# A change to a kernel

A Trainium2 kernel in raw Bass. Each change is traced through the code before it is run; then its result is given, and at the end why.

## The inputs

From the reference program:

~~~python
D_MODEL = 1024
BATCH = 1
SEQ = 256
DEPTH = 2
CTX_LEN = 256
GRID_W = 64
N_BRANCH = 3
BRANCH_W = D_MODEL // 2
RET_HEADS = 4
RET_DK = BRANCH_W // RET_HEADS
DIFF_HEADS = 4
DIFF_DV = BRANCH_W // DIFF_HEADS
DIFF_DQK = DIFF_DV // 2
MLP_GROUPS = 4
MLP_GW = BRANCH_W // MLP_GROUPS
CHUNK = 128
RET_CHUNK = 128
Q_BLOCK = 128
ROPE_BASE = 10000.0
EPS = 1e-6
KV_SIZES = (BRANCH_W, BRANCH_W, BRANCH_W, BRANCH_W)
REST_SIZES = (BRANCH_W,) * 7 + (N_BRANCH * D_MODEL,)
IN_SIZES = KV_SIZES + REST_SIZES
KV_COLS = 4 * BRANCH_W
IN_COLS = KV_COLS + 7 * BRANCH_W + N_BRANCH * D_MODEL
HEAD_DIM = 64
SB_HEADS = 8
FOX_HEADS = 8
DSA_HEADS = 8
DSA_KV_HEADS = 2
DSA_GROUP = DSA_HEADS // DSA_KV_HEADS
IDX_HEADS = 4
IDX_DIM = 64
BRANCH_WIDTH = SB_HEADS * HEAD_DIM
D_FF = 4 * D_MODEL
ROPE_THETA = 500000.0
ROT_DIM = HEAD_DIM // 4
TOPK_MAX = 256
NORM_EPS = 1e-6
COL_TOTAL = sum(COL_SIZES)
COL_SPLITS = tuple(sum(COL_SIZES[:i + 1]) for i in range(len(COL_SIZES) - 1))
def setup_inputs(seed=0):
    out = dict(first_inputs(seed))
    for name, value in second_inputs(seed + 1).items():
        if name != "x":
            out[name + "_2"] = value
    return out
def setup_inputs(seed=0):
    import zlib
    import numpy as np
    out = dict(_drawn_inputs(seed))
    spreads = {}
    factors = {'diff_lambda_k': 4.013, 'g_mix_2': 2.68, 'g_final_2': 2.712}
    for name, (base, spread) in spreads.items():
        noise = np.random.default_rng([zlib.crc32(name.encode()), seed]).standard_normal(out[name].shape)
        drawn = base * np.exp(spread * noise) if base else spread * noise
        out[name] = jnp.asarray(drawn.astype(out[name].dtype))
    for name, factor in factors.items():
        out[name] = (out[name] * factor).astype(out[name].dtype)
    return out
~~~

## The kernel

This version passes the check below. Parts that the changes do not touch are left out, as marked.

~~~python
import math
from contextlib import ExitStack, contextmanager
import numpy as np
import concourse.bass as bass
from concourse import mybir
F32, F32R, BF16, I32 = mybir.dt.float32, mybir.dt.float32r, mybir.dt.bfloat16, mybir.dt.int32
ACT, ALU, AX = mybir.ActivationFunctionType, mybir.AluOpType, mybir.AxisListType
P = 128
D = 1024
S = 256
TT = S // P
KT = D // P
CH = 512
SLAB_K = 2
MODZ, MODW, MODN = 8, 3, 256
SLOTS = 4
DEPTH = 2
W = 512
# ... lines 19 to 33 left out
RK, RV, DKc, DV, RQ, RG, DQ, DG, MU, MV, MG = (i * W for i in range(11))
# ... lines 35 to 37 left out
    def __call__(self, sem, n=1):
# ... lines 39 to 53 left out
def constants():
    p = np.arange(P)
    tok = np.arange(S, dtype=np.float32)
    rows, cols = (np.arange(S) // 64).astype(np.float32), (np.arange(S) % 64).astype(np.float32)
# ... lines 58 to 61 left out
        both = np.stack([np.cos(ang), np.sin(ang)], axis=1).astype(np.float32)
# ... lines 63 to 73 left out
    parts = dict(
        ident=np.eye(P, dtype=np.float32), pick=pick.reshape(P, -1), rope_r=angles(DK1), rope_d=angles(DH), reach=reach,
# ... lines 76 to 89 left out
def packs(inp, parts, half):
# ... lines 91 to 98 left out
    return dict(cond=cond, small=np.concatenate(small, axis=1), stage=np.concatenate(stage, axis=1),
                const=np.concatenate(list(parts.values()), axis=1), pos=by_part(inp["positions_2"][0]))
def build(nc, g, out):
    sizes = {k: v.shape[1] for k, v in constants()[0].items()}
    place = {"at": (nc.sbuf_base + 31) // 32 * 32}
    def sb_at(name, shape, dt, offset):
        return nc.alloc_sbuf_tensor_at(name, shape, dt, offset=offset)
    def sb(name, shape, dt=F32):
# ... lines 107 to 111 left out
    with ExitStack() as ctx:
        def sem(name):
            return ctx.enter_context(nc.semaphore(name))
        raw = sb("raw", [P, SLOTS, SLAB_K, CH])
        whi = sb("whi", [P, SLOTS, SLAB_K, CH], F32R)
        wlo = sb("wlo", [P, SLOTS, SLAB_K, CH], F32R)
# ... lines 118 to 124 left out
        dist_parts = [[sb_at("dist0", [P, 3, TT * S], F32, zb + 32768)],
                      [sb_at(f"dist1_{n}", [P, 2 - n, TT * S], F32, zb + at) for n, at in enumerate((16384, 38912))]]
        dists = [[part[:, a] for part in parts for a in range(part.shape[1])] for parts in dist_parts]
        wsins = [sb_at(f"wsin{n}", [P, 4, P], F32, zb + at) for n, at in enumerate((40960, 20480))]
        gate_row = sb_at("gate_row", [P, D], F32, zb + 32768)
        frelu = sb_at("frelu", [P, TT, CH], F32, zb)
        gfin = sb_at("gfin", [P, D], F32, zb + 24576)
        hparts = sb("hparts", [P, 2, KT, S], F32R)
        hhi, hlo = hparts[:, 0], hparts[:, 1]
        tb = place["at"]
        tT = sb("tT", [P, 4, H1, S])
        rtmp = sb("rtmp", [P, 4, W])
        stage = sb_at("stage", [P, 3 * P + 8 * DH], F32, place["rtmp"])
        dq = stage[:, 3 * P:3 * P + 4 * DH].rearrange("p (a n) -> p a n", a=4)
        dk = stage[:, 3 * P + 4 * DH:].rearrange("p (a n) -> p a n", a=4)
        decay = sb("decay", [P, H1, TT * S])
        hctx = [[sb_at(f"hctx{q}_{n}", [P, 2, S], F32R, zb + (n * 11 * W + at) * 4) for q, at in enumerate((RG, DG))] for n in range(2)]
# ... lines 142 to 147 stand in the diff
        uhi_last = sb_at("uhi_last", [P, 4, S], F32R, tb + 16384)
        ulo_last = sb_at("ulo_last", [P, 4, S], F32R, tb + 20480)
        uhi = sb_at("uhi", [P, 4, S], F32R, tb + 8192)
        ulo = sb_at("ulo", [P, 4, S], F32R, tb + 12288)
        o = sb("o", [P, 3, TT, W])
        junk = sb_at("junk", [P, D], F32, place["o"])
        normed = sb_at("normed", [P, TT, D], F32, place["o"] + D * 4)
# ... lines 155 to 175 left out
        modT = sb("modT", [P, 2, KT, 2])
        wsT = sb("wsT", [P, 4, P])
        const = sb("const", [P, sum(sizes.values())])
# ... lines 179 to 181 left out
        ident, later, every, upto = cst["ident"], cst["later"], cst["every"], cst["upto"]
# ... lines 183 to 230 left out
        assert place["at"] <= nc.sbuf_usable_end, (place["at"], nc.sbuf_usable_end)
        g_banks = ctx.enter_context(nc.psum_tensor("G", [P, 4, CH], F32))
        a_banks = ctx.enter_context(nc.psum_tensor("A", [P, 4, CH], F32))
# ... lines 234 to 239 stand in the diff
        OUT = [A[2], A[3]]
        STATE_BANKS = {0: [A[3], A[1]], 2: [A[2], A[3]]}
        UP = [[G[0], G[1]], [A[0], A[1]]]
# ... lines 243 to 248 left out
        cond_in, consts_in, params_in, ctx_in, x_in = (sem(n) for n in ("cond_in", "consts_in", "params_in", "ctx_in", "x_in"))
        ident_in, stage_in = sem("ident_in"), sem("stage_in")
        tables_in, gains_in, final_in = sem("tables_in"), sem("gains_in"), sem("final_in")
        modz_full = [sem(f"modz_full{i}") for i in range(MODZ)]
        modw_full = [sem(f"modw_full{i}") for i in range(MODW)]
        mod_used, mod_copied = sem("mod_used"), sem("mod_copied")
        gate_ready = sem("gate_ready")
        modw_used, rows_turned, rows_summed = sem("modw_used"), sem("rows_turned"), sem("rows_summed")
# ... lines 257 to 262 stand in the diff
        lg_exp, lg_ready, lam_dot, lam_exp = sem("lg_exp"), sem("lg_ready"), sem("lam_dot"), sem("lam_exp")
        ang_ready, sin_ready = sem("ang_ready"), sem("sin_ready")
        projected, evacuated, out_projected, out_evacuated = (sem(n) for n in (
            "projected", "evacuated", "out_projected", "out_evacuated"))
# ... lines 267 to 270 left out
        rms_ready, norm_ready, h_turned, h_high, h_split = (sem(n) for n in (
            "rms_ready", "norm_ready", "h_turned", "h_high", "h_split"))
# ... lines 273 to 302 left out
        N_FIRST = sizes["ident"] + sizes["pick"]
        LAYER_SLABS = 15 * SLOTS + 12 + 8 + 8 * 8
        slabs = 3 * (17 * SLOTS + 12 + 8) + 4 * SLOTS + DEPTH * LAYER_SLABS
# ... lines 306 to 323 left out
        def _(sp):
            w = Tally(sp)
            def slab(mat, row, col, slot, n=CH):
                sp.wait_ge(lo_ready, w(lo_ready))
                src = mat[bass.ds(row, SLAB_K * P), bass.ds(col, n)].rearrange("(k p) n -> p k n", p=P)
                sp.dma_start(raw[:, slot, :, 0:n], src).then_inc(raw_full[slot], 16)
# ... lines 330 to 336 left out
            def mod_slab():
# ... lines 338 to 341 left out
                src = flat["w_mod"][l * D + q * SLAB_K * P:l * D + (q + 1) * SLAB_K * P, c * CH:(c + 1) * CH]
                src = src.rearrange("(k p) n -> p k n", p=P)
                if i < 4 * SLOTS:
                    if i >= MODZ:
                        sp.wait_ge(mod_used, w(mod_used))
                    sp.dma_start(modz[:, i % MODZ], src).then_inc(modz_full[i % MODZ], 16)
                else:
# ... lines 349 to 354 stand in the diff
            def merge(wb, wo, row_b, row_o):
                for u in range(6):
                    for s in range(2):
                        slab(wb, row_b + (u % 3) * W + s * SLAB_K * P, (u // 3) * CH, 2 * (u % 2) + s)
                for s0 in (0, 2):
                    for n in range(D // CH):
                        for s in range(2):
                            slab(wo, row_o + (s0 + s) * SLAB_K * P, n * CH, 2 * n + s)
            for n, (is_x, l, full) in enumerate(PASSES):
                if full:
# ... lines 365 to 370 stand in the diff
                        chunk(flat["w_in"], l * D, MG + W + c * CH)
                else:
                    with w.loop(4, {lo_ready.name: SLOTS}) as i:
# ... lines 374 to 376 left out
            for l in range(DEPTH):
# ... lines 378 to 393 left out
            for t in range(TT):
                for c in range(D // CH):
                    cols = slice(c * CH, (c + 1) * CH)
                    if c == 0:
                        sp.wait_ge(out_scaled, w(out_scaled))
                    else:
                        sp.wait_ge(out_ready, w(out_ready))
                    sp.dma_start(out[0][t * P:(t + 1) * P, cols], x[:, t, cols]).then_inc(out_stored, 16)
            sp.wait_ge(out_stored, w(out_stored, 16 * TT * (D // CH)))
        @block.gpsimd
        def _(pool):
            w = Tally(pool)
            pool.memset(wlo[:].bitcast(F32), 0.0).then_inc(lo_ready, SLOTS)
            def low_chunk(n):
                for s in range(SLOTS):
# ... lines 409 to 418 stand in the diff
                low_chunks(LAYER_SLABS // SLOTS - 2 - (1 if l == DEPTH - 1 else 0))
        @block.scalar
        def _(act):
            w = Tally(act)
            def link(ins):
                ins.then_inc(act_step, 1)
                act.wait_ge(act_step, w(act_step))
            def split(slot, n=CH):
                act.wait_ge(raw_full[slot], w(raw_full[slot], 16))
                act.activation(whi[:, slot, :, 0:n], raw[:, slot, :, 0:n], ACT.Copy).then_inc(hi_ready, 1)
            def split_chunk_but_last(n=CH, beside=None):
                for s in range(SLOTS - 1):
                    act.wait_ge(weights_used, w(weights_used))
# ... lines 432 to 434 left out
            def evacuate(p, dst, func, scale=None, n=CH, beside=None):
                split_chunk_but_last(n, beside)
                for t in range(TT):
                    act.wait_ge(projected, w(projected))
                    act.activation(dst[t], G[2 * p + t][:, 0:dst[t].shape[-1]], func, scale=1.0 if scale is None else scale[t])\
                       .then_inc(evacuated, 1)
                split(SLOTS - 1, n)
                if beside is not None:
                    beside(SLOTS - 1)
# ... lines 444 to 447 left out
            def late_slab(n, dst, banks, scale=None, func=ACT.Copy):
                c, s = divmod(n, SLOTS)
                if s < SLOTS - 1:
                    act.wait_ge(weights_used, w(weights_used))
# ... lines 452 to 460 left out
            def columns(dst, c):
                return [dst[:, t, bass.ds(c, CH)] for t in range(TT)]
            def norm(src):
# ... lines 464 to 466 left out
                act.activation(rms[:, 0:TT], ss[:, 0:TT], ACT.Sqrt, bias=eps[:], scale=1.0 / D).then_inc(rms_ready, 1)
            def turned_high(scale, shift, banks=HB, quarters=range(4), high=h_pairs[0]):
                for q in quarters:
                    act.wait_ge(h_turned, w(h_turned))
                    for k in range(2 * q, 2 * q + 2):
                        part = banks[q][:, (k % 2) * S:(k % 2 + 1) * S]
                        if shift is None:
                            ins = act.activation(high[q][:, k % 2], part, ACT.Copy, scale=scale(k))
# ... lines 475 to 480 stand in the diff
                            quarters, (h_ctx_pairs if n == 2 else h_pairs)[0])
            def copy_turned(dsts, scales):
                for n, (dst, scale) in enumerate(zip(dsts, scales)):
                    act.wait_ge(turned, w(turned))
                    act.activation(dst, A[n % 4][:, 0:dst.shape[-1]], ACT.Copy, scale=scale).then_inc(turned_copied, 1)
            def split_high(dsts, bank=0):
                for n, dst in enumerate(dsts, bank):
                    act.wait_ge(split_turned, w(split_turned))
                    act.activation(dst, A[n % 4][:], ACT.Copy).then_inc(split_hi, 1)
            def two_kt(buf, n=KT):
                return [buf[:, 2 * q:2 * q + 2, :].rearrange("p k s -> p (k s)") for q in range(n // 2)]
            def square_sum(src, t, n):
# ... lines 493 to 495 left out
                if n == 0:
                    act.activation(dev[:, t:t + 1], part, ACT.Identity, scale=1.0 / D, bias=eps[:]).then_inc(dev_ready, 1)
                else:
                    act.wait_ge(dev_ready, w(dev_ready))
                    act.activation(rms[:, t:t + 1], part, ACT.Sqrt, scale=1.0 / D, bias=dev[:, t:t + 1]).then_inc(rms_ready, 1)
            def branch(u):
                act.wait_ge(weights_used, w(weights_used))
# ... lines 503 to 505 left out
            def close_by_column(ready, edge):
                for n in range(D // CH):
                    act.wait_ge(weights_used, w(weights_used))
# ... lines 509 to 513 left out
            def merge(more, in_first, final=False, beside=None, first=0, edge=None):
# ... lines 515 to 520 left out
                for s in range(SLOTS):
                    if s == 2:
                        split_high(two_kt(hhi)[2:4], 2)
                    act.wait_ge(weights_used, w(weights_used))
                    split(s)
                if final:
                    for c in range(D // CH):
                        act.wait_ge(gate_spread, w(gate_spread))
                        act.activation(gate_row[:, c * CH:(c + 1) * CH], A[c][:], ACT.Copy).then_inc(gate_copied, 1)
                    act.activation(rms[:, 15:16], eps[:], ACT.Sqrt)
                if final:
                    for t in range(TT):
                        for n in range(D // CH):
                            if t == TT - 1:
                                act.wait_ge(weights_used, w(weights_used))
# ... lines 536 to 545 left out
                for n in range(D // CH):
                    act.wait_ge(weights_used, w(weights_used))
                    split(2 * n)
                    for t in range(TT):
                        act.wait_ge(projected, w(projected))
                        act.activation(oproj[:, t, n * CH:(n + 1) * CH], G[2 * n + t][:], ACT.Copy).then_inc(out_evacuated, 1)
                    split(2 * n + 1)
            act.dma_start(cx[:], g["ctx"][0].rearrange("(t p) d -> p t d", p=P)).then_inc(ctx_in, 16)
            act.dma_start(const[:, 0:N_FIRST], g["p_const"][:, 0:N_FIRST]).then_inc(ident_in, 16)
            act.dma_start(small[:], g["p_small"]).then_inc(params_in, 16)
# ... lines 556 to 568 stand in the diff
            for n, (is_x, l, full) in enumerate(PASSES):
                if n == 0:
                    act.wait_ge(ctx_in, w(ctx_in, 16))
                    norm(cx)
                    act.wait_ge(lg_ready, w(lg_ready))
                    act.activation(lgt[:, 2], lgt[:, 1], ACT.Exp, scale=-1.0).then_inc(lg_exp, 1)
# ... lines 575 to 589 stand in the diff
                    for h in heads:
                        if h >= 2:
                            act.wait_ge(decay_built, w(decay_built))
                        if h == 1 and l == 0:
                            act.wait_ge(wsT_ready, w(wsT_ready))
                        act.activation(A[1 - h % 2][:] if l == 0 else e[:, h % 2, 0], dists[l][0], ACT.Exp, scale=lg[:, l, 0, h:h + 1])
                        act.activation(e[:, h % 2, 1], dists[l][1], ACT.Exp, scale=lg[:, l, 1, h:h + 1]).then_inc(decay_exp, 1)
                if is_x:
                    pass_by(0)
# ... lines 599 to 605 stand in the diff
                            ins = act.activation(reachv[:, a, d], lg[:, l, d], ACT.Exp,
                                                 scale=cst["reach"][:, 2 * a + d:2 * a + d + 1])
                    ins.then_inc(reach_ready, 1)
                heads_dst = [((cdkT[:] if a == 2 and not is_x else tT[:, a])[:, 2 * b:2 * b + 2], DH ** -0.5 if a == 3 else 1.0)
                             for a in range(4) for b in range(2)]
                def copy_heads(g):
                    act.wait_ge(turned, w(turned))
                    dst, scale = heads_dst[g]
                    act.activation(dst.rearrange("p h s -> p (h s)"), A[g % 2][:], ACT.Copy, scale=scale).then_inc(turned_copied, 1)
# ... lines 615 to 631 left out
                def copy_ws():
                    act.wait_ge(ws_turned, w(ws_turned))
                    act.activation(wsT[:].rearrange("p a i -> p (a i)"), A[0][:], ACT.Copy).then_inc(wsT_ready, 1)
# ... lines 635 to 638 left out
                if n == 0:
                    copy_ws()
                    act.wait_ge(lg_ready, w(lg_ready))
                    act.wait_ge(tables_in, w(tables_in, 16 * N_TABLE[l]))
# ... lines 643 to 647 left out
                def copy_states():
                    for b, bank in enumerate(STATE_BANKS[n]):
                        act.wait_ge(state_sum, w(state_sum))
                        act.activation(state[:, 2 * b:2 * b + 2].rearrange("p h d n -> p (h d n)"), bank[:], ACT.Copy,
                                       scale=DK1 ** -0.5).then_inc(state_copied, 1)
# ... lines 653 to 688 left out
                for h in range(H1):
                    for i in range(TT):
                        act.wait_ge(diff_max, w(diff_max))
                        for b in range(2):
                            ins = act.activation(e[:, i, b, 0:nk], A[2 * i + b][:, 0:nk], ACT.Exp,
                                                 bias=nmx[:, i, b:b + 1], accum_out=sums[:, i, b:b + 1])
# ... lines 695 to 701 left out
                    for i in range(TT):
                        act.wait_ge(diff_turned, w(diff_turned))
                        act.activation(aT[:, i, 0:nk], A[2 * i][:, 0:nk], ACT.Copy).then_inc(diff_aT, 1)
                    late_slab(late, late_dst, G[2:4])
                    late += 1
                    for t in range(TT):
                        act.wait_ge(diff_out, w(diff_out))
                        act.activation(o[:, 2, t, h * P:(h + 1) * P], G[t][:, 0:P], ACT.Copy).then_inc(diff_read, 1)
# ... lines 710 to 718 left out
                act.activation(rms[:], ss[:], ACT.Sqrt, bias=eps[:], scale=1.0 / P).then_inc(rms_ready, 1)
# ... lines 720 to 738 left out
                def beside_merge(u):
# ... lines 740 to 745 left out
                    if u == 3 and n == 1:
# ... lines 747 to 750 left out
                        act.wait_ge(tables_in, w(tables_in, 16 * N_TABLE[1]))
                    if u == 5 and n == 1:
                        decays((0, 1), 1)
                act.wait_ge(branches_ready, w(branches_ready, 3))
# ... lines 755 to 761 stand in the diff
                    stream_high(n + 1, (0, 1))
                merge(True, True, n == 3, beside_merge, edge=edge)
                if n < 3:
                    act.wait_ge(out_evacuated, w(out_evacuated, 2 * TT))
            act.wait_ge(x_updated, w(x_updated, 3))
            def gained_high(a, l, quarters):
                turned_high(lambda k: gT[:, a, bass.ds(l, 1), k], None, HB_OUT, quarters)
            def layer(l):
# ... lines 770 to 772 left out
                if l == 0:
                    for q in range(4):
                        act.wait_ge(h_turned, w(h_turned))
                        for k in range(2 * q, 2 * q + 2):
                            ins = act.activation(hhi[:, k, P:S], HB[q][:, k % 2 * P:(k % 2 + 1) * P], ACT.Copy,
                                                 scale=gT[:, 0, bass.ds(l, 1), k])
                        ins.then_inc(h_high, 1)
# ... lines 780 to 783 left out
                scale = [rstd[:, t:t + 1] for t in range(TT)]
# ... lines 785 to 787 left out
                def copy_beside(c, s):
                    for n in BESIDE.get((c, s), ()):
                        dst = t2[:, 2 * n:min(2 * n + 2, 25)].rearrange("p b s -> p (b s)")
                        act.wait_ge(turned, w(turned))
                        act.activation(dst, A[turns["n"] % 4][:, 0:dst.shape[-1]], ACT.Copy,
                                       scale=DH ** -0.5 if n // 2 in (0, 2, 4) else 1.0).then_inc(turned_copied, 1)
                        turns["n"] += 1
                for c, col in enumerate(SECOND):
                    evacuate((c + 1) % 2, [z2[:, t, col:col + CH] for t in range(TT)], ACT.Copy, scale,
                             beside=lambda s, c=c: copy_beside(c, s))
# ... lines 798 to 802 left out
                act.activation(fg[:, 1], fg[:, 1], ACT.Exp, scale=-1.0).then_inc(forget_exp, 1)
                act.wait_ge(forget_exp, w(forget_exp))
                act.activation(fg[:, 1], fg[:, 1], ACT.Ln, bias=one[:]).then_inc(forget_log, 1)
                for n in range(LATE_FIRST):
                    late_slab(n, late_dst, G[0:2], scale)
                def copy_weights(j):
                    act.wait_ge(sm_turned, w(sm_turned))
                    act.activation(tmp[:, j % 2, 1], PAIR[j % 2][:, :, 0:3 * P], ACT.Copy).then_inc(sm_copied, 1)
                def softmax(i):
                    bank = PAIR[i % 2]
                    act.wait_ge(sm_max, w(sm_max))
                    for b in range(2):
                        for t, cols in enumerate((slice(0, P), slice(P, 3 * P))):
                            ins = act.activation(bank[:, b, cols], bank[:, b, cols], ACT.Exp,
                                                 bias=nmx[:, 2 * (i % 2) + t, b:b + 1], accum_out=hsum[:, i % 2, t, b:b + 1])
# ... lines 818 to 882 left out
                def step(j):
                    for s in range(SLOTS - 1):
                        act.wait_ge(weights_used, w(weights_used))
# ... lines 886 to 891 left out
                    else:
                        for n, pair in enumerate(UP_PAIRS):
                            act.wait_ge(up_done, w(up_done))
                            act.activation(frelu[:, n].rearrange("p (b s) -> p b s", b=2), pair[:, :, S:2 * S], ACT.Copy)                               .then_inc(up_copied, 1)
                        split(SLOTS - 1)
                        relu_sum()
                    for s in range(SLOTS):
                        act.wait_ge(weights_used, w(weights_used))
# ... lines 900 to 915 left out
                for t in range(TT):
                    for n in range(D // CH):
                        if t == TT - 1:
                            act.wait_ge(weights_used, w(weights_used))
# ... lines 920 to 923 left out
                    act.activation(x[:, t, 0:CH], frelu[:, t], ACT.Copy, scale=rstd[:, t:t + 1]).then_inc(out_scaled, 1)
# ... lines 925 to 927 left out
        def _(dve):
            w = Tally(dve)
            def link(ins):
                ins.then_inc(dve_step, 1)
                dve.wait_ge(dve_step, w(dve_step))
            def norm(src):
                dve.wait_ge(rms_ready, w(rms_ready))
                link(dve.reciprocal(rstd[:, 0:TT], rms[:, 0:TT]))
                for t in range(TT):
                    dve.tensor_scalar(normed[:, t], src[:, t], rstd[:, t:t + 1], None, ALU.mult).then_inc(norm_ready, 1)
            def stream_low(n, quarters):
# ... lines 939 to 944 stand in the diff
                    dve.wait_ge(h_high, w(h_high))
                    parts = [(k, banks[q][:, (k % 2) * S:(k % 2 + 1) * S]) for k in range(2 * q, 2 * q + 2)]
                    if shift is not None:
                        for k, part in parts:
                            ins = dve.tensor_scalar(part, part, scale(k), shift(k), ALU.mult, ALU.add)
                        link(ins)
                        both = banks[q].rearrange("p (k s) -> p k s", k=2)
                        ins = dve.tensor_tensor(low, both, high.bitcast(F32), ALU.subtract)
                    else:
                        for k, part in parts:
                            ins = dve.scalar_tensor_tensor(low[:, k % 2], part, scale(k), high[:, k % 2].bitcast(F32),
                                                           ALU.mult, ALU.subtract)
                    ins.then_inc(h_split, 1)
# ... lines 958 to 1003 left out
            def first_tile(l, b):
                dve.wait_ge(tile_turned, w(tile_turned))
                for q in range(2 * b, 2 * b + 2):
                    parts = [(k, gT[:, 0, bass.ds(l, 1), k], A[b][:, k % 4 * P:(k % 4 + 1) * P]) for k in range(2 * q, 2 * q + 2)]
# ... lines 1008 to 1097 left out
            def decay_rates():
# ... lines 1099 to 1111 left out
                dve.tensor_tensor(lg[:].rearrange("p l d h -> p (l d h)"), t1, acc, ALU.subtract).then_inc(lg_ready, 1)
            def other_constants():
                dve.wait_ge(consts_in, w(consts_in, 16 * N_CONST))
# ... lines 1115 to 1117 left out
                dve.tensor_reduce(lam[:], dq, AX.X, ALU.add).then_inc(lam_dot, 1)
# ... lines 1119 to 1124 left out
            def angles():
# ... lines 1126 to 1140 left out
                dve.tensor_scalar(ang[:, 3], ang[:, 3], -1.0, math.pi / 2, ALU.mult, ALU.add).then_inc(ang_ready, 1)
# ... lines 1142 to 1147 left out
            for n, (is_x, l, full) in enumerate(PASSES):
# ... lines 1149 to 1152 left out
                def decays(heads, l):
                    for h in heads:
                        dve.wait_ge(decay_exp, w(decay_exp))
# ... lines 1156 to 1162 stand in the diff
                    residual(cx)
                if n == 3:
                    decays((1,), l)
# ... lines 1166 to 1195 left out
                if n == 0:
                    dve.wait_ge(tables_in, w(tables_in, 16 * N_TABLE[l]))
# ... lines 1198 to 1356 left out
            def layer(l):
# ... lines 1358 to 1450 left out
                for i in range(PAIRS + 2):
                    bank, own = PAIR[i % 2], tmp[:, i % 2]
                    if i < PAIRS:
                        dve.wait_ge(sb_log, w(sb_log))
                        parts = tmpr[:, i % 2]
# ... lines 1456 to 1547 left out
        def _(pe):
            w = Tally(pe)
            def product(bank, hi, lo, slot, kk, n, first, last):
                pe.matmul(bank, hi, whi[:, slot, kk, 0:n], start=first, stop=False)
                pe.matmul(bank, hi, wlo[:, slot, kk, 0:n], start=False, stop=False)
                return pe.matmul(bank, lo, whi[:, slot, kk, 0:n], start=False, stop=last)
            def slab(banks, hi, lo, s, n=CH, tiles=TT, ready=projected, fresh=False, slot=None, free=None):
                pe.wait_ge(lo_ready, w(lo_ready))
                if fresh:
                    pe.wait_ge(h_split, w(h_split))
                for t in range(tiles):
                    if free is not None:
                        pe.wait_ge(free, w(free))
                    for kk in range(SLAB_K):
                        k = s * SLAB_K + kk
                        cols = slice(t * P, (t + 1) * P)
                        ins = product(banks[t][:, 0:n], hi[s][:, kk, cols], lo[s][:, kk, cols], s if slot is None else slot, kk, n,
                                      k == 0, k == KT - 1)
                    if s == SLOTS - 1:
# ... lines 1567 to 1572 stand in the diff
                        pe.wait_ge(free, w(free, tiles))
                    slab(banks, hi, lo, s, n, tiles, ready, fresh)
            def late_slab(n, banks):
                c, s = divmod(n, SLOTS)
                slab(banks, *h_pairs, s, ready=late_projected, free=late_evacuated if s == 0 and c > 0 else None)
# ... lines 1578 to 1599 left out
            def turn_tokens(src, banks, quarters):
                for q in quarters:
                    for b in range(2):
                        k = 2 * q + b
                        for t in range(TT):
                            ins = pe.transpose(banks[q][:, b * S + t * P:b * S + (t + 1) * P], src[:, t, k * P:(k + 1) * P], ident)
                    ins.then_inc(h_turned, 1)
# ... lines 1607 to 1612 left out
            def turn_second_tile():
                for q in range(4):
# ... lines 1615 to 1618 left out
                    ins.then_inc(h_turned, 1)
# ... lines 1620 to 1713 left out
            def branch(u):
                b = u % 3
                for s in range(2):
                    slot = 2 * (u % 2) + s
                    pe.wait_ge(lo_ready, w(lo_ready))
# ... lines 1719 to 1728 left out
                    if s == 0:
                        ins.then_inc(weights_used, 1)
            def merge(ready, y, gate=None, late_bank=False, first=0, edge=None, turn=None):
# ... lines 1732 to 1762 left out
                for n in range(D // CH):
                    for s in range(2):
                        slab(G[2 * n:2 * n + 2], *h_pairs, 2 + s, ready=ready, slot=2 * n + s)
            pe.wait_ge(lo_ready, w(lo_ready, SLOTS))
            for n, (is_x, l, full) in enumerate(PASSES):
                if n == 0:
                    pe.wait_ge(silu_c, w(silu_c))
                    for c in range(4):
# ... lines 1771 to 1783 stand in the diff
                else:
                    pe.wait_ge(h_split, w(h_split))
                    turn_tokens(normed, HB_EDGE, (3,))
                if n < 3:
                    pe.sem_inc(evacuated, 2 * TT)
                h = h_ctx_pairs if n == 2 else h_pairs
                for c in range(2):
                    if n in (1, 2):
# ... lines 1792 to 1797 stand in the diff
                    for b in range(4):
                        ins = pe.transpose(A[0][:, b * P:(b + 1) * P], wsins[l][:, b], ident)
                    ins.then_inc(ws_turned, 1)
# ... lines 1801 to 1831 left out
                if n == 2:
# ... lines 1833 to 1836 left out
                    for s in range(SLOTS):
# ... lines 1838 to 1842 left out
                        elif s < SLOTS - 1:
# ... lines 1844 to 1848 left out
                            if s == 2:
                                pe.wait_ge(h_split, w(h_split))
# ... lines 1851 to 1854 left out
                elif is_x:
                    for c in range(4):
                        banks = G[2 * (c % 2):2 * (c % 2) + 2]
# ... lines 1858 to 1974 left out
            def layer(l):
# ... lines 1976 to 2029 left out
                def head_scores(i):
                    grp, p = divmod(i, PAIRS)
                    banks = [PAIR[i % 2][:, b] for b in range(2)]
# ... lines 2033 to 2066 left out
                def running_sum(j):
                    bank, parts = PAIR[j % 2], tmpr[:, j % 2]
# ... lines 2069 to 2123 left out
                def up(j, slabs, fresh=False):
                    for s in slabs:
# ... lines 2126 to 2128 left out
                        for f in range(CH // P):
                            part = UP[j][f // 2][:, (f % 2) * S:(f % 2 + 1) * S]
                            cols = slice(f * P, (f + 1) * P)
                            for kk in range(SLAB_K):
                                k = s * SLAB_K + kk
                                high, low = whi[:, s, kk, cols], wlo[:, s, kk, cols]
# ... lines 2135 to 2194 left out
def kernel(**inputs):
# ... lines 2196 to 2198 left out
    parts, dist, head, half = constants()
# ... lines 2200 to 2207 left out
~~~

## The check

Each version is built for the chip and then run in the instruction-level simulator with its race detector on. The run must end, and the outputs must be finite and agree with the reference within bounds. A version can fail by a data race, a semaphore race, a deadlock, NaN or inf, wrong values, a read of memory that it has not written, or a refusal by the build. The simulator fills memory that was never written with NaN and refuses most reads of bytes that still belong to an earlier tile. The race detector takes semaphore waits and drains, with what follows from them, as order. Queue order serves between TensorE's matmuls and transposes, except in the row-tile case below; on another engine it does not order a compute instruction's write after an earlier compute instruction's read, whatever the distance. It also counts as data races, when nothing orders them, two engines on one PSUM bank and 32-partition quadrant, reads included; two matmuls from different row tiles of one tiling mode into one bank and quadrant; and two Pool instructions in which different Q7 cores both read or both write the same 16 partitions, the cores being counted from each operand's start partition. A wait on an engine's compute instruction covers its earlier compute instructions. Most reads of SBUF or PSUM bytes last written under another tensor's name are refused, padding included.

## Change 1, to the kernel above

~~~diff
--- before.py
+++ after.py
@@ -142,6 +142,7 @@
         h_pairs = [[buf[:, 2 * q:2 * q + 2] for q in range(KT // 2)] for buf in (hhi, hlo)]
         h_ctx_pairs = [part + pairs[2:] for part, pairs in zip(([t[:] for t in hctx[0]], [t[:] for t in hctx[1]]), h_pairs)]
         oproj = sb_at("oproj", [P, TT, D], F32, tb + 8192)
+        scaled = sb_at("scaled", [P, 2, S], F32, tb)
         t2 = sb_at("t2", [P, 25, S], F32, tb)
         osplit = sb_at("osplit", [P, 3, 2, 4, S], F32R, tb)
         ohi, olo = osplit[:, :, 0], osplit[:, :, 1]
@@ -234,6 +235,7 @@
         G = [g_banks[:, i] for i in range(4)]
         A = [a_banks[:, i] for i in range(4)]
         HB = [A[2], A[3], G[2], G[3]]
+        FIRST_TURNED = [A[2][:, 0:S], A[1][:, 0:S]]
         HB_EDGE = [A[2], A[3], A[2], A[3]]
         HB_OUT = [A[0], A[1], A[2], A[3]]
         PAIR = [a_banks[:, 0:2], g_banks[:, 2:4]]
@@ -257,6 +259,7 @@
         gate_copied, squared = sem("gate_copied"), sem("squared")
         raw_full = [sem(f"raw_full{i}") for i in range(SLOTS)]
         hi_ready, lo_ready, weights_used = sem("hi_ready"), sem("lo_ready"), sem("weights_used")
+        first_half_low, first_high, first_scaled = sem("first_half_low"), sem("first_high"), sem("first_scaled")
         eps_set = sem("eps_set")
         act_step, dve_step = sem("act_step"), sem("dve_step")
         silu_c = sem("silu_c")
@@ -349,6 +352,12 @@
                     if i >= 4 * SLOTS + MODW:
                         sp.wait_ge(modw_used, w(modw_used))
                     sp.dma_start(modw[:, i % MODW], src).then_inc(modw_full[i % MODW], 16)
+            def first_tables():
+                sp.dma_start(const[:, N_FIRST:], g["p_const"][:, N_FIRST:]).then_inc(consts_in, 16)
+                part, = dist_parts[0]
+                n = part.shape[1] * TT * S
+                sp.dma_start(part[:].rearrange("p a n -> p (a n)"), g["k_dist"][:, 0:n]).then_inc(tables_in, 16)
+                sp.dma_start(wsins[0][:], g["mlp_w_s"][0].rearrange("a i j -> i a j")).then_inc(tables_in, 16)
             sp.dma_start(cT[:].rearrange("p k a -> p (k a)"), g["p_cond"]).then_inc(cond_in, 16)
             for _ in range(4 * SLOTS):
                 mod_slab()
@@ -365,6 +374,8 @@
                     for c, col in enumerate([RK, RQ, DKc, DQ, RV, DV] + LATE):
                         for s in range(SLOTS):
                             slab(flat["w_in"], l * D + s * SLAB_K * P, col, s)
+                            if n == 0 and (c, s) == (1, 0):
+                                first_tables()
                             for _ in range(MOD_BESIDE[n].count(c * SLOTS + s)):
                                 mod_slab()
                     for c in range(3 * D // CH):
@@ -409,10 +420,19 @@
                     pool.wait_ge(hi_ready, w(hi_ready))
                     pool.tensor_tensor(wlo[:, s, :, 0:n], raw[:, s, :, 0:n], whi[:, s, :, 0:n].bitcast(F32), ALU.subtract)\
                         .then_inc(lo_ready, 1)
+            def first_low_chunk():
+                pool.wait_ge(hi_ready, w(hi_ready))
+                for kk in range(SLAB_K):
+                    pool.tensor_tensor(wlo[:, 0, kk], raw[:, 0, kk], whi[:, 0, kk].bitcast(F32), ALU.subtract)\
+                        .then_inc((first_half_low, lo_ready)[kk], 1)
+                for s in range(1, SLOTS):
+                    pool.wait_ge(hi_ready, w(hi_ready))
+                    pool.tensor_tensor(wlo[:, s], raw[:, s], whi[:, s].bitcast(F32), ALU.subtract).then_inc(lo_ready, 1)
             def low_chunks(count):
                 with w.loop(count, {hi_ready.name: SLOTS}) as i:
                     low_chunk(CH)
-            low_chunks((slabs - DEPTH * LAYER_SLABS) // SLOTS + 1)
+            first_low_chunk()
+            low_chunks((slabs - DEPTH * LAYER_SLABS) // SLOTS)
             for l in range(DEPTH):
                 low_chunk(NARROW)
                 low_chunk(NARROW)
@@ -475,6 +495,14 @@
                         else:
                             ins = act.activation(high[q][:, k % 2], part, ACT.Identity, scale=scale(k), bias=shift(k))
                     ins.then_inc(h_high, 1)
+            def first_quarter_high():
+                scale, shift = modT[:, 1, :, 1:2], modT[:, 0, :, 1:2]
+                act.wait_ge(h_turned, w(h_turned))
+                act.activation(h_pairs[0][0][:, 0], FIRST_TURNED[0], ACT.Identity, scale=scale[:, 0], bias=shift[:, 0])\
+                    .then_inc(first_high, 1)
+                act.wait_ge(first_scaled, w(first_scaled))
+                act.activation(h_pairs[0][0][:, 1], FIRST_TURNED[1], ACT.Identity, scale=scale[:, 1], bias=shift[:, 1])\
+                    .then_inc(h_high, 1)
             def stream_high(n, quarters):
                 a = 0 if PASSES[n][0] else 1
                 turned_high(lambda k: modT[:, 1, k, a:a + 1], lambda k: modT[:, 0, k, a:a + 1], HB if n == 0 else HB_EDGE,
@@ -556,13 +584,13 @@
             act.wait_ge(eps_set, w(eps_set, 3))
             act.wait_ge(cond_in, w(cond_in, 16))
             act.activation(cond[:, 8:].rearrange("p (k n) -> p k n", k=KT)[:, :, 0:2], cT[:], ACT.Silu).then_inc(silu_c, 1)
-            def tables(l):
+            def second_tables():
                 at = 0
-                for part in dist_parts[l]:
+                for part in dist_parts[1]:
                     n = part.shape[1] * TT * S
                     act.dma_start(part[:].rearrange("p a n -> p (a n)"), g["k_dist"][:, at:at + n]).then_inc(tables_in, 16)
                     at += n
-                act.dma_start(wsins[l][:], g["mlp_w_s"][l].rearrange("a i j -> i a j")).then_inc(tables_in, 16)
+                act.dma_start(wsins[1][:], g["mlp_w_s"][1].rearrange("a i j -> i a j")).then_inc(tables_in, 16)
             def mod_copy(bank, dst, chunks=2):
                 act.wait_ge(mod_used, w(mod_used, chunks * SLOTS))
                 act.activation(dst[:], bank[:, 0:MODN], ACT.Copy).then_inc(mod_copied, 1)
@@ -575,15 +603,12 @@
                     mod_copy(G[0], modrow, 4)
                     split(0)
                     act.wait_ge(modT_ready, w(modT_ready))
-                    for s in range(1, SLOTS):
+                    first_quarter_high()
+                    split(1)
+                    for s in range(2, SLOTS):
                         stream_high(n, (s - 1,))
                         split(s)
                 stream_high(n, ((3,), (2, 3), (2, 3), (3,))[n])
-                if n == 0:
-                    def later_tables(s):
-                        if s == 1:
-                            act.dma_start(const[:, N_FIRST:], g["p_const"][:, N_FIRST:]).then_inc(consts_in, 16)
-                            tables(0)
                 if n in (1, 2):
                     norm(oproj)
                 def decays(heads, l):
@@ -599,7 +624,7 @@
                     if n == 3:
                         decays((2, 3), l)
                 else:
-                    evacuate(0, columns(z, RK), ACT.Copy, beside=later_tables if n == 0 else None)
+                    evacuate(0, columns(z, RK), ACT.Copy)
                 def reach(l):
                     for a in range(4):
                         for d in range(2):
@@ -755,7 +780,7 @@
                 if n == 3:
                     act.dma_start(esel[:].rearrange("p a n -> p (a n)").bitcast(F32), g["k_head"]).then_inc(gains_in, 16)
                 if n == 1:
-                    tables(1)
+                    second_tables()
                 def edge():
                     if n == 1:
                         act.wait_ge(modT_ready, w(modT_ready))
@@ -939,6 +964,13 @@
                 a = 0 if PASSES[n][0] else 1
                 turned_low(lambda k: modT[:, 1, k, a:a + 1], lambda k: modT[:, 0, k, a:a + 1], HB if n == 0 else HB_EDGE,
                            quarters, h_ctx_pairs if n == 2 else h_pairs)
+            def first_quarter_low():
+                scale, shift = modT[:, 1, :, 1:2], modT[:, 0, :, 1:2]
+                dve.tensor_scalar(scaled[:, 1], FIRST_TURNED[1], scale[:, 1], shift[:, 1], ALU.mult, ALU.add).then_inc(first_scaled, 1)
+                dve.wait_ge(first_high, w(first_high))
+                link(dve.tensor_scalar(scaled[:, 0], FIRST_TURNED[0], scale[:, 0], shift[:, 0], ALU.mult, ALU.add))
+                dve.wait_ge(h_high, w(h_high))
+                dve.tensor_tensor(h_pairs[1][0], scaled[:], h_pairs[0][0].bitcast(F32), ALU.subtract).then_inc(h_split, 1)
             def turned_low(scale, shift, banks=HB, quarters=range(4), pairs=h_pairs):
                 for q in quarters:
                     high, low = pairs[0][q], pairs[1][q]
@@ -1156,7 +1188,9 @@
                         both = A[1 - h % 2][:] if l == 0 else e[:, h % 2, 0]
                         link(dve.tensor_tensor(both, both, e[:, h % 2, 1], ALU.mult))
                         dve.tensor_tensor(decay[:, h], both, dists[l][2], ALU.mult).then_inc(decay_built, 1)
-                stream_low(n, (range(4), (2, 3), (2, 3), (3,))[n])
+                if n == 0:
+                    first_quarter_low()
+                stream_low(n, ((1, 2, 3), (2, 3), (2, 3), (3,))[n])
                 if n == 0:
                     mod_slabs(4)
                 if n == 1:
@@ -1567,6 +1601,16 @@
                         ins.then_inc(ready, 1)
                 if s < SLOTS - 1:
                     ins.then_inc(weights_used, 1)
+            def first_slab(banks, hi, lo):
+                pe.wait_ge(first_half_low, w(first_half_low))
+                pe.wait_ge(h_split, w(h_split))
+                for kk in range(SLAB_K):
+                    if kk == 1:
+                        pe.wait_ge(lo_ready, w(lo_ready))
+                    for t in range(TT):
+                        cols = slice(t * P, (t + 1) * P)
+                        ins = product(banks[t][:], hi[0][:, kk, cols], lo[0][:, kk, cols], 0, kk, CH, kk == 0, False)
+                ins.then_inc(weights_used, 1)
             def chunk(banks, hi, lo, n=CH, free=None, tiles=TT, ready=projected, fresh=False):
                 for s in range(SLOTS):
                     if s == 0 and free is not None:
@@ -1771,13 +1815,17 @@
                         if c == 3:
                             pe.wait_ge(ident_in, w(ident_in, 16))
                             pe.wait_ge(norm_ready, w(norm_ready, TT))
-                            turn_tokens(normed, HB, range(4))
+                            for k in range(2):
+                                for t in range(TT):
+                                    ins = pe.transpose(FIRST_TURNED[k][:, t * P:(t + 1) * P], normed[:, t, k * P:(k + 1) * P], ident)
+                            ins.then_inc(h_turned, 1)
+                            turn_tokens(normed, HB, (1, 2, 3))
                         for s in range(SLOTS):
                             mod_slab(G[0])
                     pe.wait_ge(mod_copied, w(mod_copied))
                     mod_turn(A[0], modrow)
                     for r in range(32):
-                        pe.transpose(A[1][:, r % 4 * P:(r % 4 + 1) * P], normed[:, 0, r % 8 * P:(r % 8 + 1) * P], ident)
+                        pe.transpose(G[1][:, r % 4 * P:(r % 4 + 1) * P], normed[:, 0, r % 8 * P:(r % 8 + 1) * P], ident)
                 elif n < 3:
                     pe.wait_ge(h_split, w(h_split, 2))
                     turn_tokens(normed, HB_EDGE, (2, 3))
@@ -1792,6 +1840,9 @@
                         pe.wait_ge(out_evacuated, w(out_evacuated, TT))
                     pe.wait_ge(evacuated, w(evacuated, TT))
                     for s in range(SLOTS):
+                        if n == 0 and c == 0 and s == 0:
+                            first_slab(G[0:2], *h)
+                            continue
                         slab(G[2 * c:2 * c + 2], *h, s, fresh=c == 0 and (n == 0 or s >= 2), ready=rope_in if is_x else projected)
                 def turn_ws():
                     pe.wait_ge(tables_in, w(tables_in, 16 * N_TABLE[l]))
~~~

### Trace

1. The diff, in order.
- `scaled` is [P,2,S] F32 at `tb`, over the start of `tT`; no new space.
- `FIRST_TURNED` names A[2][:,0:S] and A[1][:,0:S].
- Semaphores `first_half_low`, `first_high`, `first_scaled` are added.
- SP gains `first_tables`: const tail, dist0, wsin0, issued at n=0, (c,s)=(1,0).
- Pool gains `first_low_chunk`: slot 0 goes in two halves, and the loop count drops by one.
- ACT gains `first_quarter_high`; `tables` becomes `second_tables`; the `later_tables` hook goes.
- DVE gains `first_quarter_low`; its stream starts at quarter 1.
- PE gains `first_slab`; quarter 0 turns into A[2] and A[1]; 32 filler transposes move from A[1] to G[1].

2. Pool counts. The memset gives `lo_ready` 4. Slot 0 waits `hi_ready` 1, writes wlo[:,0,0] with `first_half_low` 1, then wlo[:,0,1] with `lo_ready` 5. Slots 1, 2, 3 wait hi 2, 3, 4 and give lo 6, 7, 8. One chunk plus count-1 chunks equals the old total. Does the second half need another hi wait? No, the one split covers both kk. Both halves start at partition 0 with [P,512] operands, so each Q7 core keeps its own partitions. The memset is ordered before these writes through `lo_ready`, SP's slab wait, `raw_full` and `hi_ready`.

3. PE `first_slab`. It waits `first_half_low` 1 and `h_split` 1, runs kk=0 for t=0,1 into G[0] and G[1], then waits `lo_ready` 4+1=5 at kk=1. Both banks start with start=True at kk=0 only, and each bank gets six matmuls; the groups lie in separate banks. Could kk=0 read whi early? Pool waited for `hi_ready` before its first half, so whi slot 0 is ordered. `weights_used` rises once, as in `slab`; s=1 then waits lo 6 and `h_split` 2. This closes.

4. Raw refill. Slab 4, the first into slot 0 again, waits `lo_ready` 5. That is Pool's second half, and the wait covers its first half too. The refill is safe.

5. Tables. After slab 4, SP sends const tail, dist0 and wsin0. dist0 covers 3*512*4=6144 bytes, zb+32768 to zb+38912; wsin0 covers 2048 bytes from zb+40960. In z with t=1 starting at 22528, these are the RG, DQ, DG and MV columns, while RK and RQ are the first two chunks, so early z writes miss them. The count stays two increments of `tables_in` and one of `consts_in`. Layer 1's transfers come after ACT's n=0 `tables_in` wait. Any other early tensor in these bytes has its declaration among the omitted lines; no printed conflict exists.

6. Filler transposes. G[1] is next written by `first_slab` on PE, with start=True. ACT's `mod_copy` reads G[0], and the HB quarters use A[3], G[2], G[3]. No other engine uses G[1] in that interval, and FIRST_TURNED[1] is no longer overwritten by filler.

7. PSUM handover. PE writes k=0 into A[2] and k=1 into A[1], then raises `h_turned` once. ACT reads A[2] and raises `first_high`; DVE reads A[1] and raises `first_scaled`. ACT then waits `first_scaled` before reading A[1], and DVE waits `first_high` before reading A[2]. The same bank is never read by both at once. ACT waits `first_scaled` after issuing its first activation, and DVE's first instruction needs nothing from that activation, so no cycle forms.

8. Is A[1] written before DVE's first read? DVE has no `h_turned` wait here. ACT's wait on `modT_ready` is fed from `mod_turn(A[0], modrow)`, which PE issues after those transposes. If DVE builds modT, its wait for that turn covers them, since a PE wait covers earlier PE instructions. The lines that build modT are left out.

9. Buffer `scaled`. DVE writes [:,1], then [:,0] through `link`; the link wait covers both. It next waits `h_high` 1, which ACT raises after both halves of high, and subtracts [P,2,S] operands. Both SBUF inputs start at partition 0. The first writer of these bytes under the name `scaled` is DVE, before its read. Later `tT` copies follow `h_split`, PE work and `turned`. The scalars are [P,1] slices of modT, index 1 matching a=1 for context.

10. Who orders modT before the first DVE instruction?
`dve.tensor_scalar(scaled[:, 1], FIRST_TURNED[1], scale[:, 1], shift[:, 1], ...)`
It takes both pointer scalars from modT and has no wait in front of it inside `first_quarter_low`, nor at its call, `if n == 0: first_quarter_low()`. ACT by contrast has `act.wait_ge(modT_ready, w(modT_ready))` before `first_quarter_high`.

11. The former order. DVE's `turned_low` began with `dve.wait_ge(h_high, w(h_high))`. ACT raised `h_high` only after waiting `modT_ready`, so that wait brought modT's completion back to DVE. For k=0 the new `first_high` wait still does this. For k=1 nothing printed does, because this instruction precedes any ACT signal.

12. Does DVE queue order serve? ACT waits for modT from another engine; PE cannot write SBUF, and the additions to the turned PSUM rows fit DVE, which also runs `mod_slabs`. The Trainium skill's VectorE page says the DRAIN does not make a same-engine read-after-write safe: a [P,1] statistic used as the next operation's scalar reads stale without a semaphore. The checker likewise takes only waits and drains as order on DVE. The kernel links such pairs elsewhere, for instance the reciprocal before `norm`'s scaling. A link after the last modT write could stand in the omitted lines, but raising `modT_ready` alone orders that instruction for ACT, which waits on it, and not for DVE unless DVE waits on it too.

13. Forecast. Counts, slot reuse, banks and table transfers close. The weak access is the first DVE scaling, which reads modT[:,0..1,1] ahead of any printed wait that carries the modT write to DVE. The removed `h_high` wait was the printed carrier. A data race on modT is the likely first report; only an unseen wait after the modT write would let the version through.

Verdict before the run: it fails with a data race (chance of passing: 40 in 100).

### Result

The version passed the check.

## Why change 1 passed

A near version failed with a data race:

~~~text
PsumBankConflict: PSUM bank conflict (core 0): Activation READ(A) and the earlier DVE READ(A) both use PSUM bank 6, partitions 0-31, and nothing orders them: the earlier instruction is DVE instruction #29 and engine Activation is only synchronized with DVE instructions through #27.
[cut]
~~~

From that version to this one:

~~~diff
--- before.py
+++ after.py
@@ -236,4 +236,5 @@
         A = [a_banks[:, i] for i in range(4)]
         HB = [A[2], A[3], G[2], G[3]]
+        FIRST_TURNED = [A[2][:, 0:S], A[1][:, 0:S]]
         HB_EDGE = [A[2], A[3], A[2], A[3]]
         HB_OUT = [A[0], A[1], A[2], A[3]]
@@ -259,5 +260,5 @@
         raw_full = [sem(f"raw_full{i}") for i in range(SLOTS)]
         hi_ready, lo_ready, weights_used = sem("hi_ready"), sem("lo_ready"), sem("weights_used")
-        first_half_low = sem("first_half_low")
+        first_half_low, first_high, first_scaled = sem("first_half_low"), sem("first_high"), sem("first_scaled")
         eps_set = sem("eps_set")
         act_step, dve_step = sem("act_step"), sem("dve_step")
@@ -495,4 +496,12 @@
                             ins = act.activation(high[q][:, k % 2], part, ACT.Identity, scale=scale(k), bias=shift(k))
                     ins.then_inc(h_high, 1)
+            def first_quarter_high():
+                scale, shift = modT[:, 1, :, 1:2], modT[:, 0, :, 1:2]
+                act.wait_ge(h_turned, w(h_turned))
+                act.activation(h_pairs[0][0][:, 0], FIRST_TURNED[0], ACT.Identity, scale=scale[:, 0], bias=shift[:, 0])\
+                    .then_inc(first_high, 1)
+                act.wait_ge(first_scaled, w(first_scaled))
+                act.activation(h_pairs[0][0][:, 1], FIRST_TURNED[1], ACT.Identity, scale=scale[:, 1], bias=shift[:, 1])\
+                    .then_inc(h_high, 1)
             def stream_high(n, quarters):
                 a = 0 if PASSES[n][0] else 1
@@ -595,5 +604,7 @@
                     split(0)
                     act.wait_ge(modT_ready, w(modT_ready))
-                    for s in range(1, SLOTS):
+                    first_quarter_high()
+                    split(1)
+                    for s in range(2, SLOTS):
                         stream_high(n, (s - 1,))
                         split(s)
@@ -953,17 +964,17 @@
                 a = 0 if PASSES[n][0] else 1
                 turned_low(lambda k: modT[:, 1, k, a:a + 1], lambda k: modT[:, 0, k, a:a + 1], HB if n == 0 else HB_EDGE,
-                           quarters, h_ctx_pairs if n == 2 else h_pairs, n == 0)
-            def turned_low(scale, shift, banks=HB, quarters=range(4), pairs=h_pairs, beside=False):
+                           quarters, h_ctx_pairs if n == 2 else h_pairs)
+            def first_quarter_low():
+                scale, shift = modT[:, 1, :, 1:2], modT[:, 0, :, 1:2]
+                dve.tensor_scalar(scaled[:, 1], FIRST_TURNED[1], scale[:, 1], shift[:, 1], ALU.mult, ALU.add).then_inc(first_scaled, 1)
+                dve.wait_ge(first_high, w(first_high))
+                link(dve.tensor_scalar(scaled[:, 0], FIRST_TURNED[0], scale[:, 0], shift[:, 0], ALU.mult, ALU.add))
+                dve.wait_ge(h_high, w(h_high))
+                dve.tensor_tensor(h_pairs[1][0], scaled[:], h_pairs[0][0].bitcast(F32), ALU.subtract).then_inc(h_split, 1)
+            def turned_low(scale, shift, banks=HB, quarters=range(4), pairs=h_pairs):
                 for q in quarters:
                     high, low = pairs[0][q], pairs[1][q]
+                    dve.wait_ge(h_high, w(h_high))
                     parts = [(k, banks[q][:, (k % 2) * S:(k % 2 + 1) * S]) for k in range(2 * q, 2 * q + 2)]
-                    if beside:
-                        for k, part in parts:
-                            ins = dve.tensor_scalar(scaled[:, k % 2], part, scale(k), shift(k), ALU.mult, ALU.add)
-                        link(ins)
-                        dve.wait_ge(h_high, w(h_high))
-                        dve.tensor_tensor(low, scaled[:], high.bitcast(F32), ALU.subtract).then_inc(h_split, 1)
-                        continue
-                    dve.wait_ge(h_high, w(h_high))
                     if shift is not None:
                         for k, part in parts:
@@ -1178,5 +1189,7 @@
                         link(dve.tensor_tensor(both, both, e[:, h % 2, 1], ALU.mult))
                         dve.tensor_tensor(decay[:, h], both, dists[l][2], ALU.mult).then_inc(decay_built, 1)
-                stream_low(n, (range(4), (2, 3), (2, 3), (3,))[n])
+                if n == 0:
+                    first_quarter_low()
+                stream_low(n, ((1, 2, 3), (2, 3), (2, 3), (3,))[n])
                 if n == 0:
                     mod_slabs(4)
@@ -1803,5 +1816,9 @@
                             pe.wait_ge(ident_in, w(ident_in, 16))
                             pe.wait_ge(norm_ready, w(norm_ready, TT))
-                            turn_tokens(normed, HB, range(4))
+                            for k in range(2):
+                                for t in range(TT):
+                                    ins = pe.transpose(FIRST_TURNED[k][:, t * P:(t + 1) * P], normed[:, t, k * P:(k + 1) * P], ident)
+                            ins.then_inc(h_turned, 1)
+                            turn_tokens(normed, HB, (1, 2, 3))
                         for s in range(SLOTS):
                             mod_slab(G[0])
@@ -1809,5 +1826,5 @@
                     mod_turn(A[0], modrow)
                     for r in range(32):
-                        pe.transpose(A[1][:, r % 4 * P:(r % 4 + 1) * P], normed[:, 0, r % 8 * P:(r % 8 + 1) * P], ident)
+                        pe.transpose(G[1][:, r % 4 * P:(r % 4 + 1) * P], normed[:, 0, r % 8 * P:(r % 8 + 1) * P], ident)
                 elif n < 3:
                     pe.wait_ge(h_split, w(h_split, 2))
~~~

The risky place is the first quarter, where DVE scales turned tokens while ACT also reads them. The near version did this with both halves in `HB[0]`, which is `A[2]`. Its `beside` branch scaled `part` from that bank before `dve.wait_ge(h_high, w(h_high))`, while ACT read the same bank. With G and A four banks each, `A[2]` fits the message's bank 6. That #29 is one of those scalings is likely, since the message names only READ(A).

The deciding rule comes from the check and the message: two engines' reads of one bank and quadrant must be ordered. The Trainium skill's PSUM page agrees, counting read against read as a collision.

This version gives each half its own bank. DVE starts on `A[1]` and ACT on `A[2]`. They swap only after handshakes: ACT does `act.wait_ge(first_scaled, w(first_scaled))` before `A[1]`, and DVE does `dve.wait_ge(first_high, w(first_high))` before `A[2]`. Each first read needs nothing from the other's second, so no cycle forms. The filler transposes move to `G[1]`; left in `A[1]`, they would overwrite the half now kept there (not run). Later quarters again wait for `h_high` before DVE reads.

On a chip. No chip run of this version is shown, and a pass in the simulator leaves that open.

The trace in hindsight. The forecast in step 13 and the verdict went wrong; what steps 10 to 12 say of the printed lines holds. Step 10 found no printed wait before `dve.tensor_scalar(scaled[:, 1], FIRST_TURNED[1], ...)` and step 11 called the lost `h_high` wait the former carrier of modT to DVE and found no other printed one. Step 8 had already said that the lines building modT are left out, so the missing order was inferred from unprinted code. Step 12 even admitted that a `link` could stand there, yet step 13 still ranked the race as likely. What the printed code offered was the `link` helper, `ins.then_inc(dve_step, 1)` followed by a wait, used for such same-engine pairs, as after the reciprocal in `norm`. That made an ordered modT at least as plausible, though it proves nothing.

The pass indicates that the checker found that read ordered; the line doing so is not printed. Step 7 reached the real risk and closed it with the right waits. The counts in steps 2 to 4 and the byte placement in step 5 recount correctly.

To carry over. When a change lets ACT and DVE share freshly turned PSUM data, check that their unordered reads lie in different banks and that each swap has its own wait. When a removed wait carried another operand's order as well, an unprinted producer leaves that question open and is not itself a finding.
